# A change to a kernel

A Trainium2 kernel in Tile. Each change is traced through the code before it is run; then its result is given, and at the end why.

## The inputs

From the reference program:

~~~python
D_MODEL = 1024
BATCH = 1
SEQ = 256
DEPTH = 2
HEAD_DIM = 64
MLA_HEADS = 6
MLA_NOPE = 64
MLA_ROPE = 32
MLA_V = 64
MLA_QK = MLA_NOPE + MLA_ROPE
Q_LORA = 256
KV_LORA = 128
SWA_HEADS = 6
SWA_KV_HEADS = 2
SWA_GROUP = SWA_HEADS // SWA_KV_HEADS
WINDOW = 128
SB_HEADS = 4
BLOCK = 128
NUM_BUCKETS = 32
MAX_DISTANCE = 128
D_FF = 2816
ROPE_THETA = 10000.0
EPS = 1e-6
MLA_WIDTH = MLA_HEADS * MLA_V
SWA_WIDTH = SWA_HEADS * HEAD_DIM
SB_WIDTH = SB_HEADS * HEAD_DIM
D_MIX = MLA_WIDTH + SWA_WIDTH + SB_WIDTH
IN_SIZES = (Q_LORA, KV_LORA, MLA_ROPE,
            SWA_HEADS * HEAD_DIM, SWA_KV_HEADS * HEAD_DIM, SWA_KV_HEADS * HEAD_DIM,
            3 * SB_HEADS * HEAD_DIM)
D_IN = Q_LORA + KV_LORA + MLA_ROPE + (SWA_HEADS + 2 * SWA_KV_HEADS) * HEAD_DIM + 3 * SB_HEADS * HEAD_DIM
kernel_name = "hybrid_mla_swa_stickbreak_macaron"
_drawn_inputs = setup_inputs
def setup_inputs(seed: int = 0) -> dict:
    key = jax.random.key(seed)
    ks = jax.random.split(key, 24)
    f32 = jnp.float32
    def nrm(k, shape, scale):
        return jax.random.normal(k, shape, f32) * scale
    def gain(k, shape):
        return 1.0 + 0.1 * jax.random.normal(k, shape, f32)
    x = jax.random.normal(ks[0], (BATCH, SEQ, D_MODEL), f32)
    c = jax.random.normal(ks[1], (BATCH, D_MODEL), f32)
    offset = jax.random.randint(ks[2], (BATCH, 1), 0, 4096, dtype=jnp.int32)
    positions = offset + jnp.arange(SEQ, dtype=jnp.int32)[None, :]
    return {
        "x": x,
        "c": c,
        "positions": positions,
        "rel_bias": nrm(ks[3], (NUM_BUCKETS, SWA_HEADS), 0.5),
        "norm_g": gain(ks[4], (DEPTH, 3, D_MODEL)),
        "w_mod": nrm(ks[5], (DEPTH, D_MODEL, 9 * D_MODEL), 0.5 * D_MODEL ** -0.5),
        "b_mod": nrm(ks[6], (DEPTH, 9 * D_MODEL), 0.02),
        "w_ffn1_gu": nrm(ks[7], (DEPTH, D_MODEL, 2 * D_FF), D_MODEL ** -0.5),
        "w_ffn1_down": nrm(ks[8], (DEPTH, D_FF, D_MODEL), D_FF ** -0.5),
        "w_in": nrm(ks[9], (DEPTH, D_MODEL, D_IN), D_MODEL ** -0.5),
        "q_a_norm": gain(ks[10], (DEPTH, Q_LORA)),
        "kv_a_norm": gain(ks[11], (DEPTH, KV_LORA)),
        "w_uq": nrm(ks[12], (DEPTH, Q_LORA, MLA_HEADS * MLA_QK), Q_LORA ** -0.5),
        "w_ukv": nrm(ks[13], (DEPTH, KV_LORA, MLA_HEADS * (MLA_NOPE + MLA_V)), KV_LORA ** -0.5),
        "mla_q_norm": gain(ks[14], (DEPTH, MLA_QK)),
        "mla_k_norm": gain(ks[15], (DEPTH, MLA_QK)),
        "swa_q_norm": gain(ks[16], (DEPTH, HEAD_DIM)),
        "swa_k_norm": gain(ks[17], (DEPTH, HEAD_DIM)),
        "sinks": nrm(ks[18], (DEPTH, SWA_HEADS), 0.5),
        "out_norm": gain(ks[19], (DEPTH, D_MIX)),
        "w_out": nrm(ks[20], (DEPTH, D_MIX, D_MODEL), D_MIX ** -0.5),
        "w_ffn2_gu": nrm(ks[21], (DEPTH, D_MODEL, 2 * D_FF), D_MODEL ** -0.5),
        "w_ffn2_down": nrm(ks[22], (DEPTH, D_FF, D_MODEL), D_FF ** -0.5),
    }
def setup_inputs(seed=0):
    import zlib
    import numpy as np
    out = dict(_drawn_inputs(seed))
    spreads = {}
    factors = {'q_a_norm': 5.026,
     'mla_q_norm': 5.45,
     'mla_k_norm': 5.632,
     'swa_q_norm': 4.911,
     'swa_k_norm': 5.381,
     'sinks': 34.649}
    for name, (base, spread) in spreads.items():
        noise = np.random.default_rng([zlib.crc32(name.encode()), seed]).standard_normal(out[name].shape)
        drawn = base * np.exp(spread * noise) if base else spread * noise
        out[name] = __import__('jax').numpy.asarray(drawn.astype(out[name].dtype))
    for name, factor in factors.items():
        out[name] = (out[name] * factor).astype(out[name].dtype)
    return out
~~~

## The kernel

This version passes the check below. Parts that the changes do not touch are left out, as marked.

~~~python
from contextlib import ExitStack
import concourse.bass as bass
import concourse.tile as tile
from concourse import mybir
from concourse._compat import with_exitstack
F32 = mybir.dt.float32
F32R = mybir.dt.float32r
BF16 = mybir.dt.bfloat16
I32 = mybir.dt.int32
U8 = mybir.dt.uint8
AF = mybir.ActivationFunctionType
ALU = mybir.AluOpType
AX = mybir.AxisListType
P = 128
T = 256
D = 1024
KD = 8
# ... lines 18 to 27 left out
def split_const(v, parts, bits):
    import math
    out = []
    for _ in range(parts):
# ... lines 32 to 34 left out
        out.append(c)
        v -= c
    return out
def two_pi_parts():
# ... lines 39 to 42 left out
    for _ in range(5):
# ... lines 44 to 46 left out
        out.append(float(c))
        v -= c
    return out
@with_exitstack
def trunk_kernel(ctx: ExitStack, tc: tile.TileContext, x, c, positions, rel_bias, norm_g, w_mod, b_mod,
                 w_ffn1_gu, w_ffn1_down, w_in, q_a_norm, kv_a_norm, w_uq, w_ukv, mla_q_norm, mla_k_norm,
                 swa_q_norm, swa_k_norm, sinks, out_norm, w_out, w_ffn2_gu, w_ffn2_down, consts, out):
    nc = tc.nc
    ACT, DVE, POOL, PE, SP = nc.scalar, nc.vector, nc.gpsimd, nc.tensor, nc.sync
# ... lines 56 to 62 stand in the diff
    ps = ctx.enter_context(tc.tile_pool(name="ps", bufs=4, space=bass.MemoryType.PSUM))
    def pmm():
        return ps.tile([P, 512], F32, tag="mm", name="mm")
    def pacc():
        return ps.tile([P, 512], F32, tag="acc", name="acc")
    cst = const.tile([P, 2 * P + 16], F32, name="cst")
    SP.dma_start(cst, consts)
    ident = cst[:, 0:P]
    tri = cst[:, P:2 * P]
    freqs = cst[:, 2 * P:2 * P + 16]
    x_raw = raw_p.tile([P, 2, D], F32, tag="raw", name="x_raw")
    SP.dma_start(x_raw, x.rearrange("o (b p) d -> p (o b) d", p=P))
    rows = raw_p.tile([P, 3 * P], F32, tag="raw", name="rows")
# ... lines 76 to 101 left out
    nones = const.tile([P, P], F32, name="nones")
    DVE.memset(nones, -1.0)
    ntri = const.tile([P, P], F32, name="ntri")
    DVE.tensor_scalar(ntri, tri, -1.0, None, op0=ALU.mult)
    nhalf = const.tile([P, 16], F32, name="nhalf")
    DVE.memset(nhalf, -0.5)
    ident_b = const.tile([P, P], BF16, name="ident_b")
    DVE.tensor_copy(ident_b, ident)
    mq_b = const.tile([P, P], BF16, name="mq_b")
    DVE.tensor_scalar(mq_b, tri, -1.0, -NEG, op0=ALU.add, op1=ALU.mult)
    mk_b = const.tile([P, P], BF16, name="mk_b")
    DVE.tensor_scalar(mk_b, tri, NEG, None, op0=ALU.mult)
    triT = const.tile([P, P], F32, name="triT")
    tt_ps = pmm()
    PE.transpose(tt_ps[:, 0:P], tri, ident)
    DVE.tensor_copy(triT, tt_ps[:, 0:P])
    ntriT = const.tile([P, P], F32, name="ntriT")
    DVE.tensor_scalar(ntriT, triT, -1.0, 1.0, op0=ALU.mult, op1=ALU.add)
    gtm = const.tile([P, P], U8, name="gtm")
    DVE.tensor_scalar(gtm, tri, 0.5, None, op0=ALU.is_lt)
# ... lines 122 to 126 left out
    for i, r in enumerate((r1, r2, r3)):
        n = (78, 128, 24)[i]
        o = (0, 78, 206)[i]
        cp = pmm()
        PE.transpose(cp[:, 0:n], r[0:n], ident[0:n, 0:n])
        DVE.tensor_copy(cols[:, o:o + n], cp[:, 0:n])
    cond = const.tile([P, 8], F32, name="cond")
    ACT.activation(cond, cols[:, 0:8], AF.Silu)
    c_ng = cols[:, 8:56].rearrange("p (l n r) -> p l n r", l=2, n=3)
    c_on = cols[:, 56:72].rearrange("p (l r) -> p l r", l=2)
    c_qa = cols[:, 72:76].rearrange("p (l r) -> p l r", l=2)
    c_kva = cols[:, 76:78]
    c_bm = cols[:, 78:222].rearrange("p (l v r) -> p l v r", l=2, v=9)
    c_mq = cols[:, 222:224]
    c_mk = cols[:, 224:226]
    c_sq = cols[:, 226:228]
# ... lines 143 to 150 stand in the diff
        ACT.activation(sq, xT[:, d], AF.Square)
        if d:
            DVE.tensor_tensor(ssum, ssum, sq, op=ALU.add)
    for d in range(KD):
        tp = pmm()
        for b in range(2):
            PE.transpose(tp[:, b * P:(b + 1) * P], x_raw[:, b, d * P:(d + 1) * P], ident)
        DVE.tensor_copy(xT[:, d], tp[:, 0:T])
        accum_square(d)
    modc = const.tile([P, 2, 9, 8], F32, name="modc")
    def mod_finish(l, v, m, s, d):
        DVE.tensor_tensor(m, s, c_bm[:, l, v, d], op=ALU.add)
        if v in (1, 4, 7):
            DVE.scalar_tensor_tensor(m, m, 1.0, c_ng[:, l, v // 3, d], op0=ALU.add, op1=ALU.mult)
        elif v in (2, 8):
            DVE.tensor_scalar(m, m, 0.5, None, op0=ALU.mult)
    def mod_accumulate(macc, mr, k):
        if k == 0:
            DVE.tensor_scalar(macc, mr, cond[:, 0:1], None, op0=ALU.mult)
        else:
            DVE.scalar_tensor_tensor(macc, mr, cond[:, k:k + 1], macc, op0=ALU.mult, op1=ALU.add)
    def mod_vec(l, v):
        macc = mod_p.tile([P, D], F32, tag="macc", bufs=1, name="macc")
        for k in range(KD):
            mr = mod_p.tile([P, D], F32, tag="mraw", name="mraw")
            SP.dma_start(mr, w_mod[l, k * P:(k + 1) * P, v * D:(v + 1) * D])
            mod_accumulate(macc, mr, k)
            yield
        mp = pmm()
        for d in range(KD):
            PE.matmul(mp[:, d:d + 1], macc[:, d * P:(d + 1) * P], ones[:, 0:1], start=True, stop=True)
        mod_finish(l, v, modc[:, l, v], mp[:, 0:KD], slice(0, KD))
        yield
    def mod_slices(l, v, d):
        mr = raw_p.tile([P, KD, 2, P], F32, tag="raw", name="mraw2")
        for i in range(2):
            c0 = (v + i) * D + d * P
            SP.dma_start(mr[:, :, i], w_mod[l, :, c0:c0 + P].rearrange("(k p) c -> p k c", p=P))
        macc = wk.tile([P, 2, P], F32, tag="gg", name="macc2")
        for k in range(KD):
            mod_accumulate(macc, mr[:, k], k)
        mp = pacc()
        for i in range(2):
            PE.matmul(mp[:, i:i + 1], macc[:, i], ones[:, 0:1], start=True, stop=True)
        for i in range(2):
            mod_finish(l, v + i, modc[:, l, v + i, d:d + 1], mp[:, i:i + 1], slice(d, d + 1))
    def unit(src, shape, perm=False):
        n = 1
        for e in shape:
            n *= e
        raw = raw_p.tile([P, n], F32, tag="raw", name="raw")
        pat = {2: "p (a b) -> p a b", 3: "p (a b c) -> p a b c"}[len(shape)]
        kw = dict(zip("abc", shape))
        rw = raw.rearrange(pat, **kw)
        if len(shape) == 3:
            for i in range(shape[1]):
# ... lines 207 to 225 stand in the diff
        PE.matmul(o, wl, ah, start=False, stop=stop)
    def scale_x(l, n, d):
        DVE.tensor_scalar(xa[:, d], xT[:, d], modc[:, l, 3 * n + 1, d:d + 1], None, op0=ALU.mult)
    def token_scale():
        sp = pmm()
        for b in range(2):
            PE.matmul(sp[:, b:b + 1], ssum[:, b * P:(b + 1) * P], ones[:, 0:1], start=True, stop=True)
        v = wk.tile([P, 2], F32, tag="nv", name="nv")
        DVE.tensor_scalar(v, sp[:, 0:2], 1.0 / D, EPS, op0=ALU.mult, op1=ALU.add)
        r = wk.tile([P, 2], F32, tag="nr", name="nr")
        POOL.tensor_tensor(r, v, nhalf[:, 0:2], op=ALU.pow)
        rb = pmm()
# ... lines 238 to 245 stand in the diff
            DVE.tensor_tensor(t, xa[:, d], rb, op=ALU.mult)
            ACT.activation(hh[:, d], t, AF.Identity, bias=sh)
            DVE.scalar_tensor_tensor(hl[:, d], t, sh, hh[:, d].bitcast(F32), op0=ALU.add, op1=ALU.subtract)
# ... lines 249 to 263 stand in the diff
                    residual(l, v, e, acc[e // 2][:, (e % 2) * T:(e % 2 + 1) * T], nxt)
# ... lines 265 to 274 stand in the diff
            for u in range(KD // kn):
# ... lines 276 to 283 stand in the diff
                    for a in range(2):
# ... lines 285 to 292 stand in the diff
                f = f0 + t
                if f % 2 == 0:
                    gt[f // 2] = g_p.tile([P, 2, 2, T], F32R, tag="g", name="g")
                g = gt[f // 2][:, f % 2]
                sg = wk.tile([P, T], F32, tag="sg", name="sg")
                ACT.activation(sg, banks[t][:, 0:T], AF.Silu)
                gg = wk.tile([P, T], F32, tag="gg", name="gg")
                DVE.tensor_tensor(gg, sg, banks[t][:, T:2 * T], op=ALU.mult)
                ACT.activation(g[:, 0], gg, AF.Copy)
                DVE.tensor_tensor(g[:, 1], gg, g[:, 0].bitcast(F32), op=ALU.subtract)
        def opening(d):
            mod_slices(0, 0, d)
            t = wk.tile([P, T], F32, tag="sg", name="nt")
            DVE.tensor_scalar(t, xa[:, d], modc[:, 0, 1, d:d + 1], modc[:, 0, 0, d:d + 1], op0=ALU.mult, op1=ALU.add)
            ACT.activation(hh[:, d], t, AF.Copy)
            DVE.tensor_tensor(hl[:, d], t, hh[:, d].bitcast(F32), op=ALU.subtract)
        acc = []
        def dn():
            j = min(gt)
            if not acc:
                acc.extend(pacc() for _ in range(4))
            w = unit(wd[j * 2 * P:(j + 1) * 2 * P].rearrange("(k p) c -> p k c", p=P), (2, D))
            g = gt.pop(j)
# ... lines 316 to 322 stand in the diff
            f0 += G
        for _ in bg:
            pass
        while gt:
            dn()
    bias = const.tile([P, 6, 2, P], F32, name="bias")
    ropet = const.tile([P, 2, 2, 2, 64], F32, name="ropet")
    def rope_tables():
        with tc.tile_pool(name="rt", bufs=1) as rp:
# ... lines 332 to 341 left out
            r = rp.tile(n, F32, name="rr")
            parts = two_pi_parts()
            src = ang
            for _ in range(2):
# ... lines 346 to 349 left out
                DVE.tensor_tensor(kb, kf, ka, op=ALU.subtract)
                for cc in parts:
                    for kk in (ka, kb):
                        DVE.scalar_tensor_tensor(r, kk, -cc, src, op0=ALU.mult, op1=ALU.add)
# ... lines 354 to 356 left out
            cs = rp.tile([P, 2, 2, 16], F32, name="cs")
# ... lines 358 to 371 left out
    def bias_table(bp):
# ... lines 373 to 396 left out
        DVE.tensor_tensor(rel, rel, rl, op=ALU.add)
        dt = bp.tile([P, 16, 6], F32, name="dt")
        DVE.tensor_tensor(dt, tab[:, 1:32:2], tab[:, 0:32:2], op=ALU.subtract)
        relf = rel.rearrange("p b k -> p (b k)")
        yield
        def flat(a):
            return a.rearrange("p h b k -> p h (b k)")
        def select(lo, n, dst):
            if n == 2:
                ind = bp.tile([P, T], F32, tag="ind", bufs=2, name="ind")
                DVE.tensor_scalar(ind, relf, BUCKET_START[lo] - 0.5, None, op0=ALU.is_ge)
                for h in range(6):
                    ACT.activation(flat(dst)[:, h], ind, AF.Identity, bias=tab[:, lo, h:h + 1],
                                   scale=dt[:, lo // 2, h:h + 1])
                yield
                return
            yield from select(lo, n // 2, dst)
            other = bp.tile([P, 6, 2, P], F32, tag=f"lv{n}", name="other")
            yield from select(lo + n // 2, n // 2, other)
            mask = bp.tile([P, T], U8, tag="mask", bufs=2, name="mask")
            DVE.tensor_scalar(mask, relf, BUCKET_START[lo + n // 2 - 1] - 0.5, None, op0=ALU.is_ge)
            for g in range(2):
# ... lines 419 to 421 left out
                yield
        yield from select(0, 32, bias)
        mq = bp.tile([P, P], F32, name="mq")
        DVE.tensor_scalar(mq, tri, -1.0, -NEG, op0=ALU.add, op1=ALU.mult)
        DVE.tensor_tensor(bias[:, :, 0], bias[:, :, 0],
                          mq.rearrange("p (o k) -> p o k", o=1).to_broadcast([P, 6, P]), op=ALU.add)
        yield
    def weave(chains):
        live = [[] for _ in chains]
        while any(chains) or any(live):
            for c, v in zip(chains, live):
                if c and len(v) < 2:
                    v.append(c.pop(0))
                for g in list(v):
# ... lines 436 to 441 stand in the diff
        gv = ap.tile([P, 2, 3], F32, name="gv")
        gr = ap.tile([P, 2, 3], F32, name="gr")
        def heads3(a):
            return a.rearrange("p (h d) -> p h d", h=3)
        def spread(a, n):
            return a.rearrange("p (h o) -> p h o", o=1).to_broadcast([P, a.shape[-1], n])
        def over_heads(a, n):
            return a.rearrange("p (o d) -> p o d", o=1).to_broadcast([P, n, a.shape[-1]])
        def natural(c0, n, nu):
            if 2 * n <= 512:
                bank = pacc()
                banks = [bank[:, 0:n], bank[:, n:2 * n]]
            else:
                banks = [pacc()[:, 0:n] for _ in range(2)]
            shared = 2 * n <= 512
            step = KD // nu
            for u in range(nu):
                wh, wl = unit(wi[:, u * step:(u + 1) * step, c0:c0 + n], (step, n))
                for b in range(2):
# ... lines 461 to 469 stand in the diff
            for u in range(2):
                wh, wl = unit(wi[:, u * 4:(u + 1) * 4, c0:c0 + n * P], (4, n * P), perm)
                for i in range(n):
# ... lines 473 to 479 stand in the diff
            for b in range(2):
                jk = aw.tile([P, 384], F32, tag="pr", name="junk")
                ACT.activation(jk[:, 0:z - a], o_nat[:, b, a:z], AF.Square, accum_out=gss[:, b, gi:gi + 1])
            DVE.tensor_scalar(gv[:, :, gi], gss[:, :, gi], 1.0 / (z - a), EPS, op0=ALU.mult, op1=ALU.add)
            POOL.tensor_tensor(gr[:, :, gi], gv[:, :, gi], nhalf[:, 0:2], op=ALU.pow)
            for b in range(2):
                DVE.tensor_scalar(o_nat[:, b, a:z], o_nat[:, b, a:z], gr[:, b, gi:gi + 1], None, op0=ALU.mult)
            for d in range(a // P, z // P):
                tp = pmm()
                for b in range(2):
                    PE.transpose(tp[:, b * P:(b + 1) * P], o_nat[:, b, d * P:(d + 1) * P], ident)
                g = c_on[:, l, d:d + 1]
# ... lines 492 to 497 stand in the diff
        cT = ap.tile([P, 3, T], F32, tag="s4", name="cT")
        for b in range(2):
            ACT.activation(rawl[:, b], lat[b], AF.Copy)
        for i in range(3):
            tp = pmm()
            for b in range(2):
                PE.transpose(tp[:, b * P:(b + 1) * P], rawl[:, b, i * P:(i + 1) * P], ident)
            g = c_qa[:, l, i:i + 1] if i < 2 else c_kva[:, l:l + 1]
            ACT.activation(cT[:, i], tp[:, 0:T], AF.Copy, scale=g)
        small = raw_p.tile([P, 1920], F32, tag="raw", name="small")
# ... lines 508 to 511 left out
        for b in range(2):
            for i, (a, z) in enumerate(((0, 256), (256, 384), (384, 416))):
                jk = aw.tile([P, 256], F32, tag="pr", name="junk")
                ACT.activation(jk[:, 0:z - a], rawl[:, b, a:z], AF.Square, accum_out=lss[:, i, b:b + 1])
        lv = ap.tile([P, 2, 2], F32, name="lv")
        DVE.tensor_scalar(lv[:, 0], lss[:, 0], 1.0 / 256, EPS, op0=ALU.mult, op1=ALU.add)
        DVE.tensor_scalar(lv[:, 1], lss[:, 1], 1.0 / 128, EPS, op0=ALU.mult, op1=ALU.add)
        lr = ap.tile([P, 2, 2], F32, name="lr")
        POOL.tensor_tensor(lr, lv, nhalf[:, 0:4].rearrange("p (a b) -> p a b", a=2), op=ALU.pow)
        lr2 = ap.tile([P, 2, 2], F32, name="lr2")
        DVE.tensor_tensor(lr2, lr, lr, op=ALU.mult)
        qcat = ap.tile([P, 2, 6, 96], F32, tag="s1", name="qcat")
        kcat = ap.tile([P, 2, 6, 96], F32, tag="s2", name="kcat")
# ... lines 525 to 527 left out
        def rope(dst, src, tb, n, nm):
            ta = aw.tile([P, n, 32], F32, tag="ropa" + nm, name="ropa")
            t2 = aw.tile([P, n, 32], F32, tag="ropb" + nm, name="ropb")
            DVE.tensor_tensor(ta, src, over_heads(tb[:, 0:32], n), op=ALU.mult)
            DVE.tensor_tensor(t2[:, :, 0:16], src[:, :, 16:32], over_heads(tb[:, 32:48], n), op=ALU.mult)
            DVE.tensor_tensor(t2[:, :, 16:32], src[:, :, 0:16], over_heads(tb[:, 48:64], n), op=ALU.mult)
            DVE.tensor_tensor(dst, ta, t2, op=ALU.add)
        for b in range(2):
# ... lines 536 to 545 left out
                sq = aw.tile([P, 3, 64], F32, tag="pr", name="ksq")
# ... lines 547 to 556 left out
            for hf in range(2):
                hs = slice(hf * 3, hf * 3 + 3)
                DVE.tensor_tensor(kcat[:, b, hs, 0:64], kps[hf][:, :, 0:64], spread(rkn[:, hs], 64), op=ALU.mult)
            DVE.tensor_tensor(kcat[:, b, :, 64:96], kr.to_broadcast([P, 6, 32]), spread(rk, 32), op=ALU.mult)
        for b in range(2):
            for hf in range(2):
                hs = slice(hf * 3, hf * 3 + 3)
                qp = pmm()
                for k in range(2):
                    PE.matmul(qp[:, 0:288], cT[:, k, b * P:(b + 1) * P], wuq[:, k, hf * 288:(hf + 1) * 288],
                              start=k == 0, stop=k == 1)
                q3 = heads3(qp[:, 0:288])
                ACT.activation(qcat[:, b, hs, 0:64], q3[:, :, 0:64], AF.Copy)
                rope(qcat[:, b, hs, 64:96], q3[:, :, 64:96], ropet[:, l, 0, b], 3, "q")
                sq = aw.tile([P, 3, 96], F32, tag="pr", name="qsq")
                ACT.activation(sq, q3, AF.Square)
                DVE.tensor_reduce(qss[:, b, hs], sq, axis=AX.X, op=ALU.add)
# ... lines 574 to 576 left out
        DVE.tensor_scalar(qv, qv, EPS, None, op0=ALU.add)
# ... lines 578 to 585 left out
        kT = ap.tile([96, 6, T], F32, name="kT")
        for h2 in range(3):
            for src, dst in ((kcat, kT), (qcat, qT)):
                tp = pmm()
                for i in range(2):
                    for b in range(2):
                        PE.transpose(tp[0:96, (i * 2 + b) * P:(i * 2 + b + 1) * P], src[:, b, h2 * 2 + i], ident)
                o = dst[:, h2 * 2:h2 * 2 + 2].rearrange("p h t -> p (h t)")
                if dst is qT:
# ... lines 595 to 600 stand in the diff
        kss2 = ap.tile([P, 2, 2], F32, name="kss2")
        for b in range(2):
            for h in range(2):
                jk = aw.tile([P, 64], F32, tag="pr", name="junk")
                ACT.activation(jk, ksv[b][:, h * 64:(h + 1) * 64], AF.Square, accum_out=kss2[:, b, h:h + 1])
            ACT.activation(vs[:, b], ksv[b][:, P:2 * P], AF.Copy)
        kv2 = ap.tile([P, 4], F32, name="kv2")
        DVE.tensor_scalar(kv2, kss2.rearrange("p b h -> p (b h)"), 1.0 / 64, EPS, op0=ALU.mult, op1=ALU.add)
        rk2 = ap.tile([P, 4], F32, name="rk2")
        POOL.tensor_tensor(rk2, kv2, nhalf[:, 0:4], op=ALU.pow)
        for b in range(2):
            DVE.tensor_tensor(kn[:, b].rearrange("p (h d) -> p h d", h=2),
                              ksv[b][:, 0:P].rearrange("p (h d) -> p h d", h=2), spread(rk2[:, 2 * b:2 * b + 2], 64),
                              op=ALU.mult)
        tp = pmm()
        for b in range(2):
            PE.transpose(tp[:, b * P:(b + 1) * P], kn[:, b], ident)
        ksT = ap.tile([P, T], F32, name="ksT")
        ACT.activation(ksT, tp[:, 0:T], AF.Copy)
# ... lines 620 to 624 left out
        for i in range(3):
            ACT.activation(sqs[:, i], qps[i], AF.Square)
            ACT.activation(qsT[:, i], qps[i], AF.Copy, scale=gs)
        rp = pmm()
        for b in range(2):
            for i in range(3):
                PE.matmul(rp[:, (b * 3 + i) * 2:(b * 3 + i) * 2 + 2], sqs[:, i, b * P:(b + 1) * P], sel2, start=True,
                          stop=True)
        rv = ap.tile([P, 2, 2, 3], F32, name="rv")
        DVE.tensor_scalar(rv.rearrange("p b s i -> p b i s"),
                          rp[:, 0:12].rearrange("p (b i s) -> p b i s", b=2, i=3), 1.0 / 64, EPS, op0=ALU.mult,
                          op1=ALU.add)
# ... lines 637 to 639 left out
        DVE.tensor_scalar(rqs, rqs, 0.125, None, op0=ALU.mult)
# ... lines 641 to 645 left out
        def mla_group(b, h0, ph):
            nk = (b + 1) * P
            hs = slice(h0, h0 + ph)
            sp = pmm()
# ... lines 650 to 657 left out
            pr = aw.tile([P, 512], F32, tag="pr", name="pr")
# ... lines 659 to 668 left out
            pT = aw.tile([P, 512], F32, tag="pT", name="pT")
# ... lines 670 to 685 left out
        def swa_group(b, s):
            rr = slice(s * 64, (s + 1) * 64)
            hs = slice(s * 3, s * 3 + 3)
            sb = aw.tile([P, 3, P], F32, tag="sb", name="sb")
            for kb in ((b - 1, b) if b else (b,)):
                sp = pmm()
# ... lines 692 to 695 left out
                if kb != b:
                    sc = dst = aw.tile([P, 3, P], F32, tag="pU", name="sc")
# ... lines 698 to 701 left out
            if b:
                DVE.copy_predicated(sb, over_heads(gtm, 3), sc)
            yield
            DVE.tensor_reduce(smx[:, b, hs], sb, axis=AX.X, op=ALU.max)
            DVE.tensor_tensor(smx[:, b, hs], smx[:, b, hs], sink[:, l, hs], op=ALU.max)
            DVE.tensor_scalar(snm[:, b, hs], smx[:, b, hs], -1.0, None, op0=ALU.mult)
            DVE.tensor_tensor(esk[:, b, hs], sink[:, l, hs], smx[:, b, hs], op=ALU.subtract)
            pr = aw.tile([P, 512], F32, tag="pr", name="pr")
            for i in range(3):
                h = s * 3 + i
                ACT.activation(pr[:, i * P:(i + 1) * P], sb[:, i], AF.Exp, bias=snm[:, b, h:h + 1],
                               accum_out=ssm[:, b, h:h + 1])
            ACT.activation(esk[:, b, hs], esk[:, b, hs], AF.Exp)
            DVE.tensor_tensor(ssm[:, b, hs], ssm[:, b, hs], esk[:, b, hs], op=ALU.add)
            DVE.reciprocal(srs[:, b, hs], ssm[:, b, hs])
            yield
            tp = pmm()
            for i in range(3):
                PE.transpose(tp[:, i * P:(i + 1) * P], pr[:, i * P:(i + 1) * P], ident)
            tp3 = tp[:, 0:384].rearrange("p (i k) -> p i k", i=3)
            pT = aw.tile([P, 512], F32, tag="pT", name="pT")
            pT3 = pT[:, 0:384].rearrange("p (i k) -> p i k", i=3)
            if b:
                DVE.tensor_tensor(pT3, tp3, over_heads(triT, 3), op=ALU.mult)
                pU = aw.tile([P, 3, P], F32, tag="pU", name="pU")
                DVE.tensor_tensor(pU, tp3, over_heads(ntriT, 3), op=ALU.mult)
            else:
                ACT.activation(pT[:, 0:384], tp[:, 0:384], AF.Copy)
            yield
            opv = pmm()
            for i in range(3):
                o = opv[:, i * 64:(i + 1) * 64]
                PE.matmul(o, pT3[:, i], vs[:, b, rr], start=True, stop=b == 0)
                if b:
                    PE.matmul(o, pU[:, i], vs[:, 0, rr], start=False, stop=True)
            DVE.tensor_tensor(heads3(o_nat[:, b, 384 + s * 192:384 + (s + 1) * 192]), heads3(opv[:, 0:192]),
                              spread(srs[:, b, hs], 64), op=ALU.mult)
# ... lines 739 to 805 stand in the diff
    def every(it, n):
        it = (1 for _ in it)
        while True:
            for _ in range(n):
                if next(it, 0) == 0:
                    return
            yield
    rb0 = token_scale()
    for d in range(KD):
        DVE.tensor_tensor(xa[:, d], xT[:, d], rb0, op=ALU.mult)
    rope_tables()
    ap = aw = None
    for l in range(DEPTH):
        if l == 0:
            with tc.tile_pool(name="bt", bufs=1) as bp:
                ffn(l, 0, w_ffn1_gu[l], w_ffn1_down[l], (l, 1),
                    every(chain(mod_vec(l, 4), mod_vec(l, 3), mod_vec(l, 2), bias_table(bp)), 10))
# ... lines 823 to 837 stand in the diff
    ov = out.rearrange("o (b p) d -> p (o b) d", p=P)
    for b in range(2):
        ot = raw_p.tile([P, D], F32, tag="raw", name="ot")
        for hf in range(2):
            tp = pmm()
            for j in range(4):
                PE.transpose(tp[:, j * P:(j + 1) * P], xT[:, hf * 4 + j, b * P:(b + 1) * P], ident)
            if hf:
                ACT.activation(ot[:, hf * 512:(hf + 1) * 512], tp, AF.Copy)
# ... lines 847 to 859 left out
def kernel(**inputs):
# ... lines 861 to 868 left out
    for name, a in ins:
        arrays[f"in_{name}_dram"] = a
        args.append(nc.dram_tensor(f"in_{name}_dram", a.shape, _mybir.dt.from_np(a.dtype), kind="ExternalInput").ap())
    for i, (shape, dtype) in enumerate(_OUTS):
        dt = _mybir.dt.from_np(_np.dtype(dtype))
        args.append(nc.dram_tensor(f"out_{i}_dram", shape, dt, kind="ExternalOutput").ap())
# ... lines 875 to 879 left out
~~~

## The check

Each version is built for the chip and then run in the instruction-level simulator with its race detector on. The run must end, and the outputs must be finite and agree with the reference within bounds. A version can fail by a data race, a semaphore race, a deadlock, NaN or inf, wrong values, a read of memory that it has not written, or a refusal by the build. The simulator fills memory that was never written with NaN and refuses most reads of bytes that still belong to an earlier tile. Tile gives a tile its slot at its first write; tiles of one tag take their slots in the order in which the code first writes them, while other ready work may be reordered; a deadlock over slots is found when the kernel is built.

## Change 1, to the kernel above

~~~diff
--- before.py
+++ after.py
@@ -56,7 +56,7 @@
     const = ctx.enter_context(tc.tile_pool(name="const", bufs=1))
     res = ctx.enter_context(tc.tile_pool(name="res", bufs=1))
     raw_p = ctx.enter_context(tc.tile_pool(name="raw", bufs=4))
-    hl_p = ctx.enter_context(tc.tile_pool(name="hl", bufs=3))
+    hl_p = ctx.enter_context(tc.tile_pool(name="hl", bufs=5))
     mod_p = ctx.enter_context(tc.tile_pool(name="mod", bufs=2))
     wk = ctx.enter_context(tc.tile_pool(name="wk", bufs=2))
     g_p = ctx.enter_context(tc.tile_pool(name="g", bufs=3))
@@ -143,8 +143,9 @@
     c_sk = cols[:, 228:230]
     xT = res.tile([P, KD, T], F32, name="xT")
     xa = res.tile([P, KD, T], F32, name="xa")
-    hh = res.tile([P, KD, T], F32R, name="hh")
-    hl = res.tile([P, KD, T], F32R, name="hl")
+    h_hi = res.tile([P, KD, T + 2], F32R, name="h_hi")
+    h_lo = res.tile([P, KD, T + 2], F32R, name="h_lo")
+    hh, hl = h_hi[:, :, 0:T], h_lo[:, :, 0:T]
     ssum = res.tile([P, T], F32, name="ssum")
     def accum_square(d):
         sq = ssum if d == 0 else wk.tile([P, T], F32, tag="sq", name="sq")
@@ -207,19 +208,26 @@
                 SP.dma_start(rw[:, :, i], src[:, :, i])
         else:
             SP.dma_start(rw, src)
-        hi = hl_p.tile([P, n], F32R, tag="hi", name="hi")
-        lo = hl_p.tile([P, n], F32R, tag="lo", name="lo")
-        if perm:
-            rv = raw.rearrange("p (k s i d) -> p s k i d", s=2, i=3, d=64)
-            hv = hi.rearrange("p (k i s d) -> p s k i d", s=2, i=3, d=64)
-            lv = lo.rearrange("p (k i s d) -> p s k i d", s=2, i=3, d=64)
-            for s in range(2):
-                ACT.activation(hv[:, s], rv[:, s], AF.Copy)
-                DVE.tensor_tensor(lv[:, s], rv[:, s], hv[:, s].bitcast(F32), op=ALU.subtract)
-        else:
-            ACT.activation(hi, raw, AF.Copy)
-            DVE.tensor_tensor(lo, raw, hi.bitcast(F32), op=ALU.subtract)
-        return hi.rearrange(pat, **kw), lo.rearrange(pat, **kw)
+        his, los = [], []
+        kw["a"] = shape[0] // 2
+        for i in range(2):
+            hi = hl_p.tile([P, n // 2], F32R, tag="hi", name="hi")
+            lo = hl_p.tile([P, n // 2], F32R, tag="lo", name="lo")
+            r = raw[:, i * n // 2:(i + 1) * n // 2]
+            if perm:
+                rv = r.rearrange("p (k s i d) -> p s k i d", s=2, i=3, d=64)
+                hv = hi.rearrange("p (k i s d) -> p s k i d", s=2, i=3, d=64)
+                lv = lo.rearrange("p (k i s d) -> p s k i d", s=2, i=3, d=64)
+                for s in range(2):
+                    ACT.activation(hv[:, s], rv[:, s], AF.Copy)
+                    DVE.tensor_tensor(lv[:, s], rv[:, s], hv[:, s].bitcast(F32), op=ALU.subtract)
+            else:
+                ACT.activation(hi, r, AF.Copy)
+                DVE.tensor_tensor(lo, r, hi.bitcast(F32), op=ALU.subtract)
+            for k in range(shape[0] // 2):
+                his.append(hi.rearrange(pat, **kw)[:, k])
+                los.append(lo.rearrange(pat, **kw)[:, k])
+        return his, los
     def mm3(o, wh, wl, ah, al, start, stop):
         PE.matmul(o, wh, ah, start=start, stop=False)
         PE.matmul(o, wh, al, start=False, stop=False)
@@ -238,8 +246,16 @@
         for b in range(2):
             PE.matmul(rb[:, b * P:(b + 1) * P], r[:, b:b + 1].to_broadcast([P, P]), ident, start=True, stop=True)
         return rb[:, 0:T]
-    def norm(l, n):
-        rb = token_scale()
+    def shifts(l, n):
+        sh = modc[:, l, 3 * n]
+        ACT.activation(h_hi[:, :, T], sh, AF.Copy)
+        DVE.tensor_tensor(h_lo[:, :, T], sh, h_hi[:, :, T].bitcast(F32), op=ALU.subtract)
+        ACT.activation(h_hi[:, :, T + 1], sh, AF.Copy)
+        DVE.tensor_tensor(h_lo[:, :, T + 1], sh, h_hi[:, :, T + 1].bitcast(F32), op=ALU.subtract)
+    def unscaled(d):
+        ACT.activation(hh[:, d], xa[:, d], AF.Copy)
+        DVE.tensor_tensor(hl[:, d], xa[:, d], hh[:, d].bitcast(F32), op=ALU.subtract)
+    def norm(l, n, rb):
         for d in range(KD):
             t = wk.tile([P, T], F32, tag="sg", name="nt")
             sh = modc[:, l, 3 * n, d:d + 1]
@@ -249,15 +265,16 @@
     def residual(l, v, d, psum, nxt):
         DVE.scalar_tensor_tensor(xT[:, d], psum, modc[:, l, v, d:d + 1], xT[:, d], op0=ALU.mult, op1=ALU.add)
         if nxt is not None:
+            scale_x(nxt[0], nxt[1], d)
+            unscaled(d)
             accum_square(d)
-            scale_x(nxt[0], nxt[1], d)
     def down(acc, w, first, last, ah, al, l, v, nxt):
         wh, wl = w
         order = [(d, i) for d in range(KD) for i in range(2)] if last else [(d, i) for i in range(2) for d in range(KD)]
         for d, i in order:
             o = acc[d // 2][:, (d % 2) * T:(d % 2 + 1) * T]
             cs = slice(d * P, (d + 1) * P)
-            mm3(o, wh[:, i, cs], wl[:, i, cs], ah(i), al(i), first and i == 0 and d % 2 == 0,
+            mm3(o, wh[i][:, cs], wl[i][:, cs], ah(i), al(i), first and i == 0 and d % 2 == 0,
                 last and i == 1 and d % 2 == 1)
             if last and i == 1 and d % 2 == 1:
                 for e in (d - 1, d):
@@ -265,10 +282,39 @@
     def ffn(l, n, wgu, wd, nxt, bg):
         gu = wgu.rearrange("(k p) (a c) -> p k a c", p=P, a=2)
         start = l == 0 and n == 0
-        groups = [6 if start else 4]
+        groups = [6] if start else []
         while sum(groups) < NFF:
             groups.append(2)
         gt = {}
+        def up_unscaled(f0):
+            banks = [[pmm() for _ in range(2)] for _ in range(2)]
+            for u in range(2):
+                w = unit(gu[:, u * 4:(u + 1) * 4, :, f0 * P:(f0 + 2) * P], (4, 2, 2 * P))
+                for k in range(4):
+                    kk = u * 4 + k
+                    for t in range(2):
+                        cs = slice(t * P, (t + 1) * P)
+                        for a in range(2):
+                            mm3(banks[t][a][:, 0:T + 2], w[0][k][:, a, cs], w[1][k][:, a, cs], h_hi[:, kk], h_lo[:, kk],
+                                kk == 0, kk == 7)
+            rb = token_scale()
+            rsb = wk.tile([P, T], F32, tag="rsb", bufs=1, name="rsb")
+            ACT.activation(rsb, rb, AF.Copy)
+            norm(l, n, rsb)
+            gt[f0 // 2] = g_p.tile([P, 2, 2, T], F32R, tag="g", name="g")
+            for t in range(2):
+                g = gt[f0 // 2][:, t]
+                sc = wk.tile([P, 2], F32, tag="shc", name="shc")
+                for a in range(2):
+                    ACT.activation(sc[:, a:a + 1], banks[t][a][:, T:T + 1], AF.Copy)
+                sg = wk.tile([P, T], F32, tag="sg", name="sg")
+                DVE.tensor_tensor(sg, banks[t][0][:, 0:T], rsb, op=ALU.mult)
+                ACT.activation(sg, sg, AF.Silu, bias=sc[:, 0:1])
+                gg = wk.tile([P, T], F32, tag="gg", name="gg")
+                DVE.tensor_tensor(gg, banks[t][1][:, 0:T], rsb, op=ALU.mult)
+                DVE.scalar_tensor_tensor(gg, gg, sc[:, 1:2], sg, op0=ALU.add, op1=ALU.mult)
+                ACT.activation(g[:, 0], gg, AF.Copy)
+                DVE.tensor_tensor(g[:, 1], gg, g[:, 0].bitcast(F32), op=ALU.subtract)
         def up(f0, G):
             banks = [pmm() if t < 4 else pacc() for t in range(G)]
             kn = 8 // G
@@ -276,8 +322,7 @@
                 if start and G == 6:
                     opening(u)
                 if kn == 1:
-                    w = [a.rearrange("p (k a) c -> p k a c", k=1)
-                         for a in unit(gu[:, u, :, f0 * P:(f0 + G) * P], (2, G * P))]
+                    w = unit(gu[:, u, :, f0 * P:(f0 + G) * P], (2, G * P))
                 else:
                     w = unit(gu[:, u * kn:(u + 1) * kn, :, f0 * P:(f0 + G) * P], (kn, 2, G * P))
                 for t in range(G):
@@ -285,8 +330,8 @@
                         for k in range(kn):
                             kk = u * kn + k
                             cs = slice(t * P, (t + 1) * P)
-                            mm3(banks[t][:, a * T:(a + 1) * T], w[0][:, k, a, cs], w[1][:, k, a, cs], hh[:, kk],
-                                hl[:, kk], kk == 0 and a == 0, kk == 7 and a == 1)
+                            wv = [v[a][:, cs] if kn == 1 else v[k][:, a, cs] for v in w]
+                            mm3(banks[t][:, a * T:(a + 1) * T], wv[0], wv[1], hh[:, kk], hl[:, kk], kk == 0 and a == 0, kk == 7 and a == 1)
             while len(gt) > 2:
                 dn()
             for t in range(G):
@@ -316,7 +361,10 @@
             down(acc, w, j == 0, j == NFF // 2 - 1, lambda i: g[:, i, 0], lambda i: g[:, i, 1], l, 3 * n + 2, nxt)
         f0 = 0
         for G in groups:
-            up(f0, G)
+            if f0 == 0 and not start:
+                up_unscaled(f0)
+            else:
+                up(f0, G)
             next(bg, None)
             while gt and 2 * (min(gt) + 1) <= f0:
                 dn()
@@ -436,6 +484,9 @@
                     if next(g, 0) == 0:
                         v.remove(g)
     def attention(l, ap, aw, bg):
+        def step(n):
+            for _ in range(n):
+                next(bg, None)
         wi = w_in[l].rearrange("(k p) c -> p k c", p=P)
         o_nat = xa.rearrange("p k t -> p (k t)").rearrange("p (b d) -> p b d", b=2)
         gss = ap.tile([P, 2, 3], F32, name="gss")
@@ -461,9 +512,28 @@
                     for k in range(step):
                         kk = u * step + k
                         ts = slice(b * P, (b + 1) * P)
-                        mm3(banks[b], hh[:, kk, ts], hl[:, kk, ts], wh[:, k], wl[:, k],
+                        mm3(banks[b], hh[:, kk, ts], hl[:, kk, ts], wh[k], wl[k],
                             kk == 0 and not (shared and b), kk == 7 and not (shared and not b))
             return banks
+        def unscaled_keys(c0):
+            banks = [pacc() for _ in range(4)]
+            for u in range(2):
+                wh, wl = unit(wi[:, u * 4:(u + 1) * 4, c0:c0 + 4 * P], (4, 4 * P))
+                for k in range(4):
+                    kk = u * 4 + k
+                    for i in range(4):
+                        cs = slice(i * P, (i + 1) * P)
+                        mm3(banks[i][:, 0:T + 2], wh[k][:, cs], wl[k][:, cs], h_hi[:, kk], h_lo[:, kk], kk == 0, kk == 7)
+            rb = token_scale()
+            rsb = wk.tile([P, T], F32, tag="rsb", bufs=1, name="rsb")
+            ACT.activation(rsb, rb, AF.Copy)
+            norm(l, 1, rsb)
+            for i in range(4):
+                sc = wk.tile([P, 2], F32, tag="shc", name="shc")
+                ACT.activation(sc, banks[i][:, T:T + 2], AF.Copy, scale=0.125 if i < 2 else 1.0)
+                t = wk.tile([P, T], F32, tag="sg", name="ct")
+                DVE.tensor_tensor(t, banks[i][:, 0:T], rsb, op=ALU.mult)
+                ACT.activation(cqk[:, i], t, AF.Identity, scale=0.125 if i < 2 else 1.0, bias=sc[:, 0:1])
         def transposed(c0, n, perm):
             banks = [pacc() for _ in range((n + 1) // 2)]
             outs = [banks[i // 2][:, (i % 2) * T:(i % 2 + 1) * T] for i in range(n)]
@@ -473,7 +543,7 @@
                     for k in range(4):
                         kk = u * 4 + k
                         cs = slice(i * P, (i + 1) * P)
-                        mm3(outs[i], wh[:, k, cs], wl[:, k, cs], hh[:, kk], hl[:, kk], kk == 0 and i % 2 == 0,
+                        mm3(outs[i], wh[k][:, cs], wl[k][:, cs], hh[:, kk], hl[:, kk], kk == 0 and i % 2 == 0,
                             kk == 7 and (i % 2 == 1 or i == n - 1))
             return outs
         def group_norm(gi, a, z):
@@ -492,6 +562,9 @@
                 ACT.activation(hh[:, d], tp[:, 0:T], AF.Copy, scale=g)
                 DVE.scalar_tensor_tensor(hl[:, d], tp[:, 0:T], g, hh[:, d].bitcast(F32), op0=ALU.mult,
                                          op1=ALU.subtract)
+        cqk = ap.tile([P, 4, T], F32, name="cqk")
+        unscaled_keys(1056)
+        step(5)
         lat = natural(0, 416, 2)
         rawl = ap.tile([P, 2, 416], F32, tag="s3", name="rawl")
         lss = ap.tile([P, 3, 2], F32, name="lss")
@@ -595,6 +668,56 @@
                     ACT.activation(o, tp[0:96], AF.Copy, scale=gq[0:96])
                 else:
                     DVE.tensor_copy(o, tp[0:96])
+        cv = natural(1568, 256, 1)
+        vc = ap.tile([P, 2, T], F32, name="vc")
+        for b in range(2):
+            ACT.activation(vc[:, b], cv[b], AF.Copy)
+        def stick_group(par):
+            rr = slice(par * 64, (par + 1) * 64)
+            def scores(z, k0, n, closed):
+                for i in range(2):
+                    PE.matmul(z[:, i * n:(i + 1) * n], cqk[rr, 2 + i, k0:k0 + P], cqk[rr, i, k0:T], start=i == 0,
+                              stop=False)
+                for i in range(2):
+                    PE.matmul(z[:, i * n:i * n + P], ident_b, mk_b, start=False, stop=closed and i == 1)
+            sps = []
+            for k0, n, t1, t2 in ((P, P, "sb", "pU"), (0, T, "pr", "pT")):
+                z = pmm()
+                scores(z, k0, n, True)
+                zz = aw.tile([P, 2 * n], F32, tag=t1, name="zz")
+                sp = aw.tile([P, 2 * n], F32, tag=t2, name="spt")
+                ACT.activation(zz, z[:, 0:2 * n], AF.Abs)
+                ACT.activation(zz, zz, AF.Exp, scale=-1.0)
+                ACT.activation(zz, zz, AF.Ln, bias=1.0)
+                DVE.scalar_tensor_tensor(sp, z[:, 0:2 * n], 0.0, zz, op0=ALU.max, op1=ALU.add)
+                sps.append((zz, sp))
+            yield
+            for j, (k0, n) in enumerate(((P, P), (0, T))):
+                z = pmm()
+                scores(z, k0, n, False)
+                if j:
+                    for i in range(2):
+                        PE.matmul(z[:, i * T + P:(i + 1) * T], nones, sps[0][1][:, i * P:(i + 1) * P], start=False,
+                                  stop=False)
+                PE.matmul(z[:, 0:2 * n], ntri, sps[j][1], start=False, stop=True)
+                ACT.activation(sps[j][0], z[:, 0:2 * n], AF.Exp)
+            a1, a0 = sps[0][0], sps[1][0]
+            yield
+            opc = pmm()
+            for i in range(2):
+                h = par + 2 * i
+                hd = slice(h * 64, (h + 1) * 64)
+                o0 = opc[:, i * 64:(i + 1) * 64]
+                o1 = opc[:, P + i * 64:P + (i + 1) * 64]
+                PE.matmul(o0, a0[:, i * T:i * T + P], vc[:, 0, hd], start=True, stop=True)
+                PE.matmul(o1, a0[:, i * T + P:(i + 1) * T], vc[:, 0, hd], start=True, stop=False)
+                PE.matmul(o1, a1[:, i * P:(i + 1) * P], vc[:, 1, hd], start=False, stop=True)
+            for b in range(2):
+                ACT.activation(o_nat[:, b, 768:1024].rearrange("p (i q d) -> p q i d", i=2, q=2)[:, par],
+                               opc[:, b * P:(b + 1) * P].rearrange("p (i d) -> p i d", i=2), AF.Copy)
+            yield
+        weave([[stick_group(0)], [stick_group(1)]])
+        step(8)
         ksv = natural(800, 256, 1)
         kn = aw.tile([P, 2, P], F32, tag="pU", name="kn")
         vs = ap.tile([P, 2, P], F32, name="vs")
@@ -739,67 +862,16 @@
             yield
         mla = [mla_group(0, 0, 3), mla_group(0, 3, 3), mla_group(1, 0, 2), mla_group(1, 2, 2), mla_group(1, 4, 2)]
         swa = [swa_group(b, s) for b in range(2) for s in range(2)]
+        step(8)
         weave([mla, swa])
-        cps = transposed(1056, 4, False)
-        cqk = ap.tile([P, 4, T], F32, tag="s1", name="cqk")
-        for i in range(4):
-            ACT.activation(cqk[:, i], cps[i], AF.Copy, scale=0.125 if i < 2 else 1.0)
-        cv = natural(1568, 256, 1)
-        vc = ap.tile([P, 2, T], F32, tag="s2", name="vc")
-        for b in range(2):
-            ACT.activation(vc[:, b], cv[b], AF.Copy)
+        step(9)
+        group_norm(2, 768, 1024)
         group_norm(0, 0, 384)
         group_norm(1, 384, 768)
-        def stick_group(par):
-            rr = slice(par * 64, (par + 1) * 64)
-            def scores(z, k0, n, closed):
-                for i in range(2):
-                    PE.matmul(z[:, i * n:(i + 1) * n], cqk[rr, 2 + i, k0:k0 + P], cqk[rr, i, k0:T], start=i == 0,
-                              stop=False)
-                for i in range(2):
-                    PE.matmul(z[:, i * n:i * n + P], ident_b, mk_b, start=False, stop=closed and i == 1)
-            sps = []
-            for k0, n, t1, t2 in ((P, P, "sb", "pU"), (0, T, "pr", "pT")):
-                z = pmm()
-                scores(z, k0, n, True)
-                zz = aw.tile([P, 2 * n], F32, tag=t1, name="zz")
-                sp = aw.tile([P, 2 * n], F32, tag=t2, name="spt")
-                ACT.activation(zz, z[:, 0:2 * n], AF.Abs)
-                ACT.activation(zz, zz, AF.Exp, scale=-1.0)
-                ACT.activation(zz, zz, AF.Ln, bias=1.0)
-                DVE.scalar_tensor_tensor(sp, z[:, 0:2 * n], 0.0, zz, op0=ALU.max, op1=ALU.add)
-                sps.append((zz, sp))
-            yield
-            for j, (k0, n) in enumerate(((P, P), (0, T))):
-                z = pmm()
-                scores(z, k0, n, False)
-                if j:
-                    for i in range(2):
-                        PE.matmul(z[:, i * T + P:(i + 1) * T], nones, sps[0][1][:, i * P:(i + 1) * P], start=False,
-                                  stop=False)
-                PE.matmul(z[:, 0:2 * n], ntri, sps[j][1], start=False, stop=True)
-                ACT.activation(sps[j][0], z[:, 0:2 * n], AF.Exp)
-            a1, a0 = sps[0][0], sps[1][0]
-            yield
-            opc = pmm()
-            for i in range(2):
-                h = par + 2 * i
-                hd = slice(h * 64, (h + 1) * 64)
-                o0 = opc[:, i * 64:(i + 1) * 64]
-                o1 = opc[:, P + i * 64:P + (i + 1) * 64]
-                PE.matmul(o0, a0[:, i * T:i * T + P], vc[:, 0, hd], start=True, stop=True)
-                PE.matmul(o1, a0[:, i * T + P:(i + 1) * T], vc[:, 0, hd], start=True, stop=False)
-                PE.matmul(o1, a1[:, i * P:(i + 1) * P], vc[:, 1, hd], start=False, stop=True)
-            for b in range(2):
-                ACT.activation(o_nat[:, b, 768:1024].rearrange("p (i q d) -> p q i d", i=2, q=2)[:, par],
-                               opc[:, b * P:(b + 1) * P].rearrange("p (i d) -> p i d", i=2), AF.Copy)
-            yield
-        weave([[stick_group(0)], [stick_group(1)]])
-        group_norm(2, 768, 1024)
         acc = [pacc() for _ in range(4)]
-        for j in range(4):
+        for n, j in enumerate((3, 0, 1, 2)):
             w = unit(w_out[l, j * 2 * P:(j + 1) * 2 * P].rearrange("(k p) c -> p k c", p=P), (2, D))
-            down(acc, w, j == 0, j == 3, lambda i: hh[:, 2 * j + i], lambda i: hl[:, 2 * j + i], l, 5, (l, 2))
+            down(acc, w, n == 0, n == 3, lambda i: hh[:, 2 * j + i], lambda i: hl[:, 2 * j + i], l, 5, (l, 2))
     def chain(*its):
         for it in its:
             yield from it
@@ -823,15 +895,11 @@
             ap = ctx.enter_context(tc.tile_pool(name="ap", bufs=1))
             aw = ctx.enter_context(tc.tile_pool(name="aw", bufs=2))
         else:
-            norm(l, 0)
+            shifts(l, 0)
             ffn(l, 0, w_ffn1_gu[l], w_ffn1_down[l], (l, 1), every(chain(*(mod_vec(l, v) for v in (5, 7, 6, 8))), 5))
-        norm(l, 1)
-        if l == 0:
-            for v in (5, 7, 6):
-                for _ in mod_vec(l, v):
-                    pass
-        attention(l, ap, aw, None)
-        norm(l, 2)
+        shifts(l, 1)
+        attention(l, ap, aw, chain(*(mod_vec(l, v) for v in (5, 7, 6))) if l == 0 else iter(()))
+        shifts(l, 2)
         last = l + 1 == DEPTH
         ffn(l, 2, w_ffn2_gu[l], w_ffn2_down[l], None if last else (l + 1, 0),
             iter(()) if last else every(chain(mod_vec(l, 8), *(mod_vec(l + 1, v) for v in (1, 0, 4, 3, 2))), 6))
~~~

### Trace

1. The diff in order.
- `hl_p` goes from 3 to 5 buffers.
- `hh`, `hl` become views of `h_hi`, `h_lo`, which have T+2 = 258 columns.
- `unit` makes two half tiles per tag `hi`, `lo` and returns lists.
- `shifts` writes columns 256 and 257; `unscaled` writes `hh[:, d]`, `hl[:, d]`; `norm` takes `rb` as an argument.
- `residual` calls `scale_x`, `unscaled`, then `accum_square`.
- `down`, `up`, `natural`, `transposed` index lists.
- `ffn` gains `up_unscaled`: four `mm` banks, then `token_scale()`, `rsb`, `norm`.
- `attention` gains a function `step(n)`, `unscaled_keys` (four `acc` banks), and untagged `cqk`, `vc`; the stick block moves earlier.
- The output projection runs j = 3, 0, 1, 2.
- The caller uses `shifts` and passes a generator of `mod_vec` to `attention`.

2. Do the halves in `unit` line up? For `(4, 2, 256)`, n = 2048 and each half holds 1024 elements; `kw["a"]` = 2, so `[:, k]` is [P, 2, 256] and the list has 4 entries. For `(2, G*P)` with G = 6, each half is one row of 768, and `v[a][:, cs]` selects gate or up. `natural(1568, 256, 1)` gives 8 rows in two halves of 4. The perm case, (4, 384), has 768 per half, two k rows of s·i·d = 384. The indices agree. A call has two halves live per tag against 5 slots.

3. Does `hl_p` grow? Before: 2 tags × 3 × 8 KiB = 48 KiB per partition. After: 2 × 5 × 4 KiB = 40 KiB. The additions are `cqk` 4 KiB, `vc` 2 KiB, `rsb` 1 KiB, and under 0.2 KiB of extra columns and `shc`. The sum falls, so space is no concern.

4. Does `step` collide? `natural` has its own `step = KD // nu`, local to it; the calls `step(5)`, `step(8)` stand in `attention`'s scope. No collision. The three `mod_vec` generators yield 9 times each, 27 in all; the steps are 5 + 8 + 8 + 9 = 30. Hence vectors 5, 7, 6 are issued before `down` reads 5, `scale_x` reads 7 and `shifts(l, 2)` reads 6.

5. Are columns 256 and 257 written before they are read? `shifts(l, 1)` precedes `unscaled_keys`, and `shifts(l, 2)` or `shifts(l, 0)` precedes `up_unscaled`. Columns 0 to 255 come from `unscaled(d)` for all eight d in the preceding last `down`. A 258-column output is 1032 bytes, inside one 2 KiB bank, and each bank carries one group with a start at kk = 0. The Trainium skill's PSUM page limits an output to 512 fp32 columns in one bank; that holds.

6. `unscaled_keys` takes banks by `pacc()`, four of tag `acc`. `token_scale()` then asks for `sp = pmm()` and `rb = pmm()`, tag `mm`. Those four slots are not held by the keys' banks, so the chain sp, `v`, `r`, `rb`, `rsb` can complete and the four `acc` banks are read. This closes.

7. Is the same true in `up_unscaled`? The line is `banks = [[pmm() for _ in range(2)] for _ in range(2)]`: four tiles of tag `mm`. The pool is `ps = ... tile_pool(name="ps", bufs=4, space=...PSUM)`, so `mm` has four slots and `acc` the other four: 8 banks.
- Trip u = 0, k = 0: t = 0, a = 0 first writes bank 0; a = 1 bank 1; t = 1 banks 2 and 3. All four `mm` slots are taken, once the earlier `mm` tiles are released.
- Middle trip, u = 1, k = 0 (kk = 4): the same four banks accumulate.
- Last trip, kk = 7: the groups stop. Nothing has read the banks yet.
- Then `rb = token_scale()`: `sp = pmm()` is the fifth `mm` tile, and its first write is `PE.matmul(sp[:, b:b + 1], ssum...)`. It needs a slot that one of the four banks has given up.

8. Who frees a bank? Its readers are the `sc` copies of column T and the products `DVE.tensor_tensor(sg, banks[t][0][:, 0:T], rsb, op=ALU.mult)` and the `gg` line with `banks[t][1]`. All four banks are read together with `rsb`. `rsb` is written by `ACT.activation(rsb, rb, AF.Copy)`; `rb` is a further `pmm()` whose matmul reads `r`, made from `v`, made from `sp`. So sp waits for a bank's release, the release waits for rsb, rsb waits for rb, and rb waits for sp.

9. Can reordering break the cycle? Tiles of one tag are first written in code order, and `sp` comes after all four banks, so it cannot take a slot ahead of them. No other `mm` tile helps: any older one is already gone when bank 3 obtains its slot, and any later one queues behind `sp`. `banks` has no `pacc()` here, in contrast to step 6. The cycle is closed for every schedule, first reached at l = 0, n = 2, since `start` is false and f0 is 0.

10. Remaining places. In `down` of the output projection the last j is 2, so `ah(i)` is `hh[:, 4]` and `hh[:, 5]`. With `last`, the order is d outer. At d = 1 the residual rewrites chunks 0 and 1, no longer needed. At d = 5, i = 1, `residual` for e = 4, 5 calls `unscaled`, which overwrites `hh[:, 4]`, `hh[:, 5]` and the `hl` pair; d = 6 and 7 then read them as j = 2's operands. Tile orders the accesses as written, so those output channels would take unscaled x instead of the normalized mix. That is a second fault, in values, met only if the kernel runs.

11. `o_nat` aliases `xa`: `norm` in `unscaled_keys` reads `xa` before the stick block writes channels 768 to 1023, and `group_norm` reads `o_nat` before `scale_x` rewrites `xa`. The tracked accesses keep that order. In `down` of either ffn, `ah` reads `g` tiles, so `unscaled` destroys nothing there.

12. Weighing: the slot cycle of steps 7 to 9 is certain on every schedule and is found when the kernel is built, ahead of any numerical comparison. The overwrite of step 10 would give wrong values but comes later. The forecast is a deadlock over the `mm` slots between the four banks of `up_unscaled` and `token_scale`'s `sp`.

Verdict before the run: it deadlocks (chance of passing: 2 in 100).

### Result

The version deadlocked.

~~~text
DeadlockException: Deadlock detected!
Tile mm_4700 (needed by I-4701, InstMatmult from kernel.py::240) is waiting for a slot of tag 'mm' (without tag= or offset=, a tile's tag is its name) of pool 'ps' (bufs=4); all of that tag's slots are held by mm_4578, mm_4579, mm_4580, mm_4581.
Tile hi_4956 (needed by I-4958, InstActivation from kernel.py::225) is waiting for a slot of tag 'hi' (without tag= or offset=, a tile's tag is its name) of pool 'hl' (bufs=5); all of that tag's slots are held by hi_4791, hi_4795, hi_4850, hi_4854, hi_4952.
Tile macc_4936 (needed by I-4939, InstTensorScalarPtr from kernel.py::170) is waiting for a slot of tag 'macc' (without tag= or offset=, a tile's tag is its name) of pool 'mod' (bufs=1); all of that tag's slots are held by macc_4767.
Tile mraw_4943 (needed by I-4944, InstDMACopy from kernel.py::177) is waiting for a slot of tag 'mraw' (without tag= or offset=, a tile's tag is its name) of pool 'mod' (bufs=2); all of that tag's slots are held by mraw_4937, mraw_4940.
Tile raw_5227 (needed by I-5228, InstDMACopy from kernel.py::208) is waiting for a slot of tag 'raw' (without tag= or offset=, a tile's tag is its name) of pool 'raw' (bufs=4); all of that tag's slots are held by raw_4950, raw_5010, raw_5069, raw_5167.
If the tiles on a line above must be live at the same time, raise bufs= for their tag or give some of them another tag.
  line 943, in kernel: with _tile.TileContext(nc) as tc:
~~~

## Trying a fix

Steps 7 to 9 found it: mm_4578 to mm_4581 are `up_unscaled`'s banks, mm_4700 is `sp`. The banks need tag `acc`, free there, as in step 6. Step 10's overwrite is mended too: chunks 4 and 5 must finish last, keeping the new j order.

~~~diff
--- before.py
+++ after.py
@@ -271,5 +271,5 @@
     def down(acc, w, first, last, ah, al, l, v, nxt):
         wh, wl = w
-        order = [(d, i) for d in range(KD) for i in range(2)] if last else [(d, i) for i in range(2) for d in range(KD)]
+        order = [(d, i) for d in (0, 1, 2, 3, 6, 7, 4, 5) for i in range(2)] if last else [(d, i) for i in range(2) for d in range(KD)]
         for d, i in order:
             o = acc[d // 2][:, (d % 2) * T:(d % 2 + 1) * T]
@@ -288,5 +288,5 @@
         gt = {}
         def up_unscaled(f0):
-            banks = [[pmm() for _ in range(2)] for _ in range(2)]
+            banks = [[pacc() for _ in range(2)] for _ in range(2)]
             for u in range(2):
                 w = unit(gu[:, u * 4:(u + 1) * 4, :, f0 * P:(f0 + 2) * P], (4, 2, 2 * P))
~~~

The four `acc` slots come free after the preceding residuals, and `dn` asks for them only after `up_unscaled` has read its banks; `sp` and `rb` find `mm` slots. With chunks 4 and 5 last, every matmul on `hh[:, 4]` and `hh[:, 5]` precedes their overwrite, chunk 0 still starts `ssum`, and bank flags stay paired. No space is added. The remaining risk is a further fault in values or ordering hidden by the deadlock. Chance of passing: 87 in 100.

The patched version passed the check.

The run confirms that the build now finishes and that the values agree; the patched version was not run on a chip. Both edits cure faults, though neither was tested alone. Taking `sp` and `rb` from `acc` in `up_unscaled` would open the cycle as well. The new chunk order also governs both ffns, which do not need it.

## Why change 1 failed

The deciding rule is the stated one on slots: tiles of one tag get theirs in the order of their first writes, and a slot returns only after its tile's last reader. A scale that those readers need cannot come from a tile queued behind the full tag.

In the earlier passing kernel `norm` ran `token_scale()` before `up` took its banks, so the slots could be freed.

On a chip. The build stops while the instructions are being ordered, so no program exists and nothing reaches a chip.

On a chip. The build stops while the instructions are being ordered, so no program exists and nothing reaches a chip.

The trace in hindsight. Steps 7, 8 and 9 decide the outcome, and they hold. The recounts of steps 3 and 4 agree: 48 KiB against 40 KiB for `hl_p`, and 27 yields against 30 steps.

Step 10's second fault was never run by itself, but the code supports it: Tile would keep the overwrite by `unscaled(4)` and `unscaled(5)` ahead of the reads at d = 6 and 7, because it is written first. The patched version finishes chunks 6 and 7 before 4 and 5, so those reads now come first.

To carry over. When a change delays a scale until after matmuls that hold every slot of a PSUM tag, check which tag the scale's own tiles use and whether the held banks need that scale before release.
